# A change to a kernel

A Trainium2 kernel in raw Bass. Each change is traced through the code before it is run; then its result is given, and at the end why.

## The inputs

From the reference program:

~~~python
D_MODEL = 1024
BATCH = 1
SEQ = 256
DEPTH = 1
DEC_BATCH = 8
DEC_SEQ = 16
PAST_LEN = 256
CHUNK = 64
META = 16
HEAD_DIM = 64
MIX_WIDTH = D_MODEL
FOX_WIDTH = MIX_WIDTH // 2
FOX_HEADS = FOX_WIDTH // HEAD_DIM
DIFF_WIDTH = MIX_WIDTH - FOX_WIDTH
DIFF_HEADS = DIFF_WIDTH // (2 * HEAD_DIM)
N_IN = 3 * FOX_WIDTH + FOX_HEADS + 3 * DIFF_WIDTH
SPLITS = [int(i) for i in np.cumsum([FOX_WIDTH, FOX_WIDTH, FOX_WIDTH, FOX_HEADS, DIFF_WIDTH, DIFF_WIDTH, DIFF_WIDTH])[:-1]]
ROPE_THETA = 10000.0
Q_BLOCK = 128
N_EXPERTS = 32
TOP_K = 4
D_FF = D_MODEL
SWIGLU_LIMIT = 7.0
SWIGLU_ALPHA = 1.702
MOE_BLOCK = 128
RMS_EPS = 1e-6
FORGET_BIAS_INIT = 3.0
GAIN_NOISE = 0.01
LAMBDA_STD = 0.1
ROUTER_BIAS_STD = 0.01
BIAS_STD = 0.01
kernel_name = 'fox_diff_hybrid_stream_step'
F32 = jnp.float32
_drawn_inputs = setup_inputs
def setup_inputs(seed: int = 0) -> dict:
    key = jax.random.key(seed)
    ks = iter(jax.random.split(key, 32))
    def normal(shape, scale=1.0):
        return scale * jax.random.normal(next(ks), shape, F32)
    def gain(shape):
        return 1.0 + GAIN_NOISE * normal(shape)
    return {
        'x_prompt': normal((BATCH, SEQ, D_MODEL)),
        'x_sample': normal((DEC_BATCH, DEC_SEQ, D_MODEL)),
        'cache_fox_k': normal((DEPTH, DEC_BATCH, PAST_LEN, FOX_HEADS, HEAD_DIM)),
        'cache_fox_v': normal((DEPTH, DEC_BATCH, PAST_LEN, FOX_HEADS, HEAD_DIM)),
        'cache_fox_logf': jax.nn.log_sigmoid(FORGET_BIAS_INIT + normal((DEPTH, DEC_BATCH, PAST_LEN, FOX_HEADS))),
        'cache_diff_k': normal((DEPTH, DEC_BATCH, PAST_LEN, DIFF_HEADS, 2 * HEAD_DIM)),
        'cache_diff_v': normal((DEPTH, DEC_BATCH, PAST_LEN, DIFF_HEADS, 2 * HEAD_DIM)),
        'meta_tokens': normal((META, D_MODEL)),
        'attn_norm': gain((DEPTH, D_MODEL)),
        'w_in': normal((DEPTH, D_MODEL, N_IN), D_MODEL ** -0.5),
        'b_forget': FORGET_BIAS_INIT + normal((DEPTH, FOX_HEADS), 0.1),
        'fox_q_norm': gain((DEPTH, HEAD_DIM)),
        'fox_k_norm': gain((DEPTH, HEAD_DIM)),
        'diff_q_norm': gain((DEPTH, HEAD_DIM)),
        'diff_k_norm': gain((DEPTH, HEAD_DIM)),
        'lambda_q1': normal((DEPTH, HEAD_DIM), LAMBDA_STD),
        'lambda_k1': normal((DEPTH, HEAD_DIM), LAMBDA_STD),
        'lambda_q2': normal((DEPTH, HEAD_DIM), LAMBDA_STD),
        'lambda_k2': normal((DEPTH, HEAD_DIM), LAMBDA_STD),
        'diff_out_norm': gain((DEPTH, 2 * HEAD_DIM)),
        'w_out': normal((DEPTH, MIX_WIDTH, D_MODEL), MIX_WIDTH ** -0.5),
        'ffn_norm': gain((DEPTH, D_MODEL)),
        'w_router': normal((DEPTH, D_MODEL, N_EXPERTS), D_MODEL ** -0.5),
        'b_router': normal((DEPTH, N_EXPERTS), ROUTER_BIAS_STD),
        'w_gate_up': normal((DEPTH, N_EXPERTS, D_MODEL, 2 * D_FF), D_MODEL ** -0.5),
        'b_gate_up': normal((DEPTH, N_EXPERTS, 2 * D_FF), BIAS_STD),
        'w_down': normal((DEPTH, N_EXPERTS, D_FF, D_MODEL), D_FF ** -0.5),
        'b_down': normal((DEPTH, N_EXPERTS, D_MODEL), BIAS_STD),
    }
def setup_inputs(seed=0):
    import zlib
    import numpy as np
    out = dict(_drawn_inputs(seed))
    spreads = {}
    factors = {'fox_q_norm': 8.0,
     'fox_k_norm': 5.135,
     'diff_k_norm': 3.351,
     'b_gate_up': 8.0,
     'b_down': 8.0}
    for name, (base, spread) in spreads.items():
        noise = np.random.default_rng([zlib.crc32(name.encode()), seed]).standard_normal(out[name].shape)
        drawn = base * np.exp(spread * noise) if base else spread * noise
        out[name] = __import__('jax').numpy.asarray(drawn.astype(out[name].dtype))
    for name, factor in factors.items():
        out[name] = (out[name] * factor).astype(out[name].dtype)
    return out
~~~

## The kernel

This version passes the check below. Parts that the changes do not touch are left out, as marked.

~~~python
import concourse.bass as bass
from concourse import mybir
from contextlib import ExitStack
F32 = mybir.dt.float32
I32 = mybir.dt.int32
U32 = mybir.dt.uint32
ACT = mybir.ActivationFunctionType
ALU = mybir.AluOpType
AX = mybir.AxisListType
D = 1024
META, SEQ, BATCH_D, NEW, PAST = 16, 256, 8, 16, 256
HD = 64
FOX_H, DIFF_H = 8, 4
W = 512
E, TOPK, FF = 32, 4, 1024
P = 128
KC = D // P
EPS = 1e-6
# ... lines 19 to 21 left out
NTOK = META + SEQ + P
NKEY_P = META + SEQ
NKEY_S = META + PAST + NEW
SLOTS = 64
PAIRS = E // 2
CHUNKS_OVER = 3 * P // SLOTS - 1
PIECES = 12
RING = 8
# ... lines 30 to 42 left out
    c["eye4"] = np.tile(np.eye(E), (4, 1))
# ... lines 44 to 47 left out
    before = ((i[:, None] < i[None, :]) * 1.0).astype(np.float32)
    c["ones"] = np.ones((P, P))
    c["iota"] = np.tile(np.arange(64.0), (P, 1))
# ... lines 51 to 72 left out
def build(nc, io, out):
    ctx = ExitStack()
    with ctx:
        arena_t = ctx.enter_context(nc.sbuf_tensor("arena", [P, 53200], F32))
        arena = arena_t[:, :]
        psum = ctx.enter_context(nc.psum_tensor("psum", [P, 8 * 512], F32))
        banks = [psum[:, 512 * i:512 * (i + 1)] for i in range(8)]
        def sem(name):
            return ctx.enter_context(nc.semaphore(name))
        def at(off, n):
            return arena[:, off:off + n]
        def at3(off, a, b):
            return at(off, a * b).rearrange("p (a b) -> p a b", a=a)
# ... lines 86 to 90 left out
        C = {}
# ... lines 92 to 101 left out
        gcol = at(take(20), 20)
# ... lines 103 to 111 left out
        stat = at(take(48), 48)
        xeps = stat[:, 36:40]
        nc0 = take(NKEY_P)
        hnT = at3(take(8 * NTOK), 8, NTOK)
        hn0 = cur - 8 * NTOK
        oT = at3(hn0, 8, 3 * P)
        o_rows = at(hn0 + 8 * 3 * P, P)
        a0 = cur
# ... lines 120 to 154 left out
        x2n = at3(a0 + 3072, 3, D)
        XT = [at3(a0 + 6144 + 1024 * i, 8, P) for i in range(2)]
        w_rt = at3(a0 + 7168, 8, E)
        XTr = [XT[0], at3(a0 + 8192, 8, P), XT[0]]
        tg, tl, sg, ta = [[at(a0 + 8192 + 512 * j + 256 * i, 256) for i in range(2)] for j in range(4)]
        act = at(a0 + 10240, FF)
        act_rows = act.rearrange("s (q p) -> s p q", q=8)
        actT = at3(a0 + 11264, 8, P)
        rows = at(a0 + 12288, D)
        gT = at(a0 + 13312, 384)
# ... lines 165 to 170 stand in the diff
        GT = at3(lf0 + 96, 3, E)
        M = at3(lf0 + 192, 3, E)
        pRK = [at3(hn0 + 2336 + 16 * i, 3, 2) for i in range(2)]
        pG = [at3(hn0 + 2336 + 16 * i + 8, 3, 2) for i in range(2)]
        pO = at(hn0 + 2368, 1)
# ... lines 176 to 182 stand in the diff
        junk2 = act
        ident = C["ident"]
        s_const, s_rot, s_small, s_wff = sem("s_const"), sem("s_rot"), sem("s_small"), sem("s_wff")
        s_ident, s_win0b, s_bff, wff_zero = sem("s_ident"), sem("s_win0b"), sem("s_bff"), sem("wff_zero")
        ff_copied, ffn_done, ncp_done, x_scale = sem("ff_copied"), sem("ffn_done"), sem("ncp_done"), sem("x_scale")
        s_gains = sem("s_gains")
        s_gx = sem("s_gx")
        s_vec, o_turned, o_copied, h_done = sem("s_vec"), sem("o_turned"), sem("o_copied"), sem("h_done")
        actT_done, actT_a, actT_v, down_done, rows_a, rows_v = [sem(n) for n in
            ("actT_done", "actT_a", "actT_v", "down_done", "rows_a", "rows_v")]
        s_x = [sem(f"s_x{t}") for t in range(4)]
        s_win = [sem(f"s_win{b}") for b in range(6)]
        s_wout = sem("s_wout")
        ring_in = [sem(f"ring_in{i}") for i in range(RING)]
        s_ck, s_cv = [sem("s_ck0"), sem("s_ck1")], [sem("s_cv0"), sem("s_cv1")]
# ... lines 198 to 202 left out
        s_bef, bs_ready = sem("s_bef"), sem("bs_ready")
        bias_done, bias_kept, chunk_kept = sem("bias_done"), sem("bias_kept"), sem("chunk_kept")
        gates_ready, selg_ready, h_rc = sem("gates_ready"), sem("selg_ready"), sem("h_rc")
        cum_done, ncs_ready, lfT_done = sem("cum_done"), sem("ncs_ready"), sem("lfT_done")
        s_yout = sem("s_yout")
        v_step, a_step, g_step = sem("v_step"), sem("a_step"), sem("g_step")
        sq_done, ms_done, rt_done, xn_done = sem("sq_done"), sem("ms_done"), sem("rt_done"), sem("xn_done")
        vec_T, gcol_done, xT_done, hnT_a, hnT_v = sem("vec_T"), sem("gcol_done"), sem("xT_done"), sem("hnT_a"), sem("hnT_v")
        z_done, z_sq, z_ms, z_rt, z_read, z_out, z_copied = [sem(n) for n in
            ("z_done", "z_sq", "z_ms", "z_rt", "z_read", "z_out", "z_copied")]
        z_scaled, z_T, zT_copied, ff_done = sem("z_scaled"), sem("z_T"), sem("zT_copied"), sem("ff_done")
        gain_ready, zero_ready, meta_v = sem("gain_ready"), sem("zero_ready"), sem("meta_v")
        lg_v, lg_a, lf_ready, lam_v, lam_a, comb_ready = [sem(n) for n in
            ("lg_v", "lg_a", "lf_ready", "lam_v", "lam_a", "comb_ready")]
        kc_T, kc_v, kc_a, kc_g = sem("kc_T"), sem("kc_v"), sem("kc_a"), sem("kc_g")
        scored, maxed, exped, normed, turned, turn_copied, mixed, mix_copied = [sem(n) for n in
            ("scored", "maxed", "exped", "normed", "turned", "turn_copied", "mixed", "mix_copied")]
        o_sq, o_ms, o_rt = sem("o_sq"), sem("o_ms"), sem("o_rt")
# ... lines 221 to 227 stand in the diff
            ("glu_ready", "sig_ready", "act_ready", "scat_done")]
        e_step, p_step = sem("e_step"), sem("p_step")
        BLOCKS = [(512, "k", 0), (1024, "v", 0), (2056, "k", 1), (0, "q", 0), (1544, "q", 1), (2568, "v", 1)]
# ... lines 231 to 252 left out
        def free_zo(eng, u, o):
            before = o_before(u, o % 2)
# ... lines 255 to 274 left out
            return att[i]["where"] == "s" or att[i]["g"] == 1
        rows_no = {i: n for n, i in enumerate(i for i in range(NA) if by_rows(i))}
# ... lines 277 to 282 stand in the diff
        assert [units[u][0] for u in (11, 12)] == [3, 4]
        def masked(x, a):
# ... lines 285 to 324 left out
        def _(sp):
# ... lines 326 to 416 left out
            for b in range(2, BATCH_D + 2):
# ... lines 418 to 422 left out
                    load_cache(b - 2, "v")
                    load_v3(b - 2)
# ... lines 425 to 430 stand in the diff
            sp.dma_start(y[:, 2], io["x_sample"].rearrange("b i n -> (b i) n")).then_inc(s_xr, 16)
            sp.wait_ge(mixed, NA)
            sp.dma_start(w_rt, io["w_router"][0].rearrange("(k p) e -> p k e", p=P)).then_inc(s_wrt, 16)
# ... lines 434 to 440 stand in the diff
                sp.dma_start(bdn2[E * hf:E * (hf + 1)], io["b_down"][0, :, 512 * hf:512 * (hf + 1)]).then_inc(s_bdn, 16)
            for n_ in (6, 7):
                sp.dma_start(piece_slot(n_ + LEAD - RING), piece_src(0, n_)).then_inc(ring_in[n_ + LEAD - RING], 16)
            def refill(it, j):
                q = (j + RING) % (2 * PIECES)
                sp.wait_ge(piece_done, it * (2 * PIECES) + (j + 1))
                pair = it * 2 + (2 if j + RING >= 2 * PIECES else 0) + q // PIECES
                s = (q + LEAD) % RING
                sp.dma_start(piece_slot(s), piece_src(pair, q % PIECES)).then_inc(ring_in[s], 16)
# ... lines 450 to 458 left out
            for hf in range(2):
                cols = slice(512 * hf, 512 * hf + 512)
# ... lines 461 to 477 left out
        def _(g_):
            steps = [0]
            def link(ins):
                steps[0] += 1
                ins.then_inc(g_step, 1)
                g_.wait_ge(g_step, steps[0])
# ... lines 484 to 509 left out
                last = nc.gpsimd.tensor_copy(TD[qt][:, META + P * qt:META + P * (qt + 1)], C["chunk"])
# ... lines 511 to 528 left out
            def inverse_root(i):
                n = rms_no[i]
                ms, r = stat[:, 2 + n % 2:3 + n % 2], stat[:, 4 + n % 2:5 + n % 2]
                g_.wait_ge(o_sq, n + 1)
                nc.gpsimd.tensor_scalar(ms, stat[:, n % 2:n % 2 + 1], 1.0 / (2 * HD), EPS, ALU.mult, ALU.add
                                        ).then_inc(o_ms, 1)
                g_.wait_ge(o_ms, n + 1)
                if n >= 2:
                    g_.wait_ge(o_copied, rows_no[[j for j in rms_no if rms_no[j] == n - 2][0]] + 1)
                nc.gpsimd.tensor_tensor(r, ms, stat[:, 44:45], ALU.pow).then_inc(o_rt, 1)
            for i in range(-3, NA + 3):
                if 0 <= i + 3 < NA and att[i + 3]["where"] == "s":
# ... lines 541 to 547 stand in the diff
                    ins.then_inc(p_step, 1)
                    g_.wait_ge(p_step, at_(n0[0]))
                    nc.gpsimd.tensor_tensor(stat[:, 42:43], stat[:, 43:44], stat[:, 43:44], ALU.add)
                lk(nc.gpsimd.tensor_copy(pRK[u], RK[:, :, bass.ds(pair * 2, 2)]))
# ... lines 552 to 575 stand in the diff
                    build_sel(u, it * 2 + (u + 2), lambda c, u=u: it * 4 + (4 + 2 * u + c))
            def over(p, r, at_):
                g_.wait_ge(piece_done, at_(PIECES, 0))
                build_sel(0, p, lambda c: at_(4, c - 32), r)
            g_.wait_ge(gate_done, 4)
            over_blocks(g_, over)
        @block.scalar
        def _(ac):
            steps = [0]
            def link(ins):
                steps[0] += 1
                ins.then_inc(a_step, 1)
                ac.wait_ge(a_step, steps[0])
# ... lines 589 to 596 left out
            def hn_evac(t):
                r0, n = TILES[t]
                ac.wait_ge(xT_done, X_ORDER.index(t) + 1)
                for k in range(4):
                    last = nc.scalar.activation(hnT[:, k, r0:r0 + n], banks[2 * t][:, P * k:P * k + n], ACT.Copy,
                                                scale=gcol[:, k:k + 1])
# ... lines 603 to 688 left out
            def exps(i):
# ... lines 690 to 694 left out
                if x["where"] == "p":
                    for a in range(2):
                        last = nc.scalar.activation(probs2[i % 3][:, a, 0:x["nk"]], probs2[i % 3][:, a, 0:x["nk"]], ACT.Exp,
                                                    scale=-1.0, bias=stat[:, 12 + c + a:13 + c + a],
                                                    accum_out=stat[:, 18 + c + a:19 + c + a])
# ... lines 700 to 722 left out
            def square_rows(i):
# ... lines 724 to 729 left out
                nc.scalar.activation(osq, banks[6 + i % 2][:, 0:P], ACT.Square,
                                     accum_out=stat[:, n % 2:n % 2 + 1]).then_inc(o_sq, 1)
            for i in range(-2, NA + 2):
# ... lines 733 to 741 left out
                    turn_evac(i)
                if i - 1 in rms_no:
# ... lines 744 to 785 stand in the diff
                    last = nc.scalar.activation(XT[u][:, k], banks[6][:, P * k:P * (k + 1)], ACT.Copy,
                                                scale=gcol_x[:, k:k + 1])
                last.then_inc(xg_a, 1)
            def pair(at_, u, next_at=None):
                for n in range(4):
                    ac.wait_ge(glu_ready, at_(4, n + 1))
                    nc.scalar.activation(sg[n % 2], tg[n % 2], ACT.Sigmoid, scale=1.702).then_inc(sig_ready, 1)
# ... lines 793 to 795 left out
                nc.scalar.activation(actT[:, 0:4], banks[4].rearrange("p (c s) -> p c s", c=4), ACT.Copy).then_inc(actT_a, 1)
                ac.wait_ge(selT_done, at_(1, 1))
                nc.scalar.activation(gT, banks[3][:, 0:384], ACT.Copy).then_inc(selT_copied, 1)
                ac.wait_ge(down_done, at_(1, 1))
# ... lines 800 to 805 stand in the diff
                pair(at_, 0)
                ac.wait_ge(s_yout, at_(48, 64 + 48 - 48 * PAIRS))
                nc.scalar.activation(stat[:, 40:41], stat[:, 20:21], ACT.Copy)
            over_blocks(ac, over)
        @block.vector
        def _(ve):
            steps = [0]
            def link(ins):
                steps[0] += 1
                ins.then_inc(v_step, 1)
                ve.wait_ge(v_step, steps[0])
# ... lines 817 to 826 left out
            def x_scales(n_, c):
                cols = slice(c[0], c[-1] + 1)
# ... lines 829 to 1013 left out
            def o_evac(i):
# ... lines 1015 to 1021 left out
                cols = slice(SEQ + NEW * x["b"], SEQ + NEW * (x["b"] + 1))
                Ov = turned_.rearrange("p (j i q) -> p j i q", j=4, i=2)
                if x["g"] == 0:
                    for i2 in range(2):
                        half = slice(64 * i2, 64 * i2 + 64)
                        ins = nc.vector.tensor_copy(oT[half, 0:4, cols], Ov[half, :, i2, :])
                else:
                    ins = nc.vector.tensor_scalar(oT[:, 4:8, cols], Ov[:, :, 0, :], gcol[:, 16:17], None, ALU.mult)
# ... lines 1030 to 1048 left out
            def residual(n):
                t, hf = n // 2, n % 2
                ve.wait_ge(o_done, n + 1)
                cols = slice(512 * hf, 512 * hf + 512)
                nc.vector.tensor_tensor(y[:, t, cols], banks[4 + n % 2], y[:, t, cols], ALU.add).then_inc(y_added, 1)
# ... lines 1054 to 1135 stand in the diff
                                                 ALU.is_gt))
                link(nc.vector.tensor_tensor_scan(ovo[0:1, 0:80], ovf[0:1], ovf[0:1], 0.0, ALU.add, ALU.bypass))
                link(nc.vector.tensor_copy(OVI[0:1, 160:161], ovo[0:1, 79:80]))
# ... lines 1139 to 1141 left out
            def gathered(at_, u):
                ve.wait_ge(xg_done, at_(2, 2))
# ... lines 1144 to 1146 left out
                last.then_inc(xg_v, 1)
            def pair(at_, u, next_at=None):
# ... lines 1149 to 1180 left out
                for n in range(6):
                    t, hf = n // 2, n % 2
                    cols = slice(512 * hf, 512 * hf + 512)
                    ve.wait_ge(scat_done, at_(6, n + 1))
# ... lines 1185 to 1190 stand in the diff
                gathered(at_, 0)
                ve.wait_ge(s_yout, at_(48, 64 - 48 * PAIRS))
                pair(at_, 0)
            over_blocks(ve, over)
        @block.tensor
        def _(pe):
            mm = nc.tensor.matmul
            pe.wait_ge(s_ident, 16)
            pe.wait_ge(s_vec, 48)
            nc.tensor.transpose(banks[0][:, 480:497], vecs[0:17], ident[0:17, 0:17]).then_inc(vec_T, 1)
# ... lines 1201 to 1224 left out
            def gate_cumulate():
                pe.wait_ge(lf_ready, 1)
                R, later = banks[6][0:8], C["cumul"][:, P:P + 1]
                mm(R[:, 0:META], lf[0:META, 0], C["cumul"][0:META, 0:META], start=True, stop=False, skip_group_check=True)
                mm(R[:, META:NKEY_P], lf[0:META, 0], later[0:META].to_broadcast([META, SEQ]), start=True, stop=False,
                   skip_group_check=True)
                mm(R[:, META:META + P], lf[:, 1], C["cumul"][:, 0:P], start=False, stop=False, skip_group_check=True)
                mm(R[:, META + P:NKEY_P], lf[:, 1], later.to_broadcast([P, P]), start=False, stop=False,
                   skip_group_check=True)
                mm(R[:, META + P:NKEY_P], lf[:, 2], C["cumul"][:, 0:P], start=False, stop=True,
                   skip_group_check=True).then_inc(ncp_done, 1)
# ... lines 1236 to 1383 left out
            def mix(i):
# ... lines 1385 to 1390 left out
                if x["where"] == "p":
# ... lines 1392 to 1395 left out
                    for n_, (c, n, place) in enumerate(tiles):
                        first, final = n_ == 0, n_ == len(tiles) - 1
# ... lines 1398 to 1417 left out
            def turn_out(i):
                pe.wait_ge(o_copied, rows_no[i] + 1)
                nc.tensor.transpose(banks[6 + i % 2][:, 256:384], o_rows, ident).then_inc(o_turned, 1)
            def cum_cached():
# ... lines 1422 to 1424 left out
                R = banks[4][0:64]
                mm(R[:, 0:NKEY_S], lf_new[0:META + NEW].rearrange("p b h -> p (b h)"), C["cumul_s"][0:META + NEW, :],
                   start=True, stop=False, skip_group_check=True)
                for t in range(2):
                    w = lf_cache[:, t].rearrange("p b h -> p (b h)")
                    mm(R[:, P * t:P * (t + 1)], w, C["cumul"][:, 0:P], start=False, stop=False, skip_group_check=True)
                    later = C["cumul"][:, P:P + 1]
                    if t == 0:
                        mm(R[:, P:PAST], w, later.to_broadcast([P, P]), start=False, stop=False, skip_group_check=True)
# ... lines 1434 to 1444 stand in the diff
                last.then_inc(o_done, 1)
            for i in range(-2, NA + 2):
# ... lines 1447 to 1458 left out
                if i == NA:
                    pe.wait_ge(mix_copied, copy_no[NP - 1])
                    pe.wait_ge(s_wout, 64)
                    project_out(0)
                if i == NA + 1:
# ... lines 1464 to 1506 stand in the diff
                pe.wait_ge(sel_ready, at_(1, 1))
                for k in range(8):
                    for t in range(3):
                        last = mm(banks[6 + k // 4][:, P * (k % 4):P * (k % 4 + 1)], x2n[:, t, P * k:P * (k + 1)],
                                  sel[u][:, t], start=(t == 0), stop=(t == 2))
# ... lines 1512 to 1524 stand in the diff
                        for x in range(2):
                            half = slice(SLOTS * x, SLOTS * (x + 1))
                            c0 = 2 * FF * (k % 2) + 512 * n
                            last = mm(banks[n][half], XT[u][:, k, half], piece_slot(s[x])[:, c0:c0 + 512],
                                      start=False, stop=(k == 7), skip_group_check=True)
# ... lines 1530 to 1536 left out
                for hf in range(2):
                    grp = slice(E * hf, E * (hf + 1))
                    mm(banks[hf], own_e[u][grp], bdn2[grp], start=True, stop=False, skip_group_check=True)
                pe.wait_ge(y_added, at_(6, Y_BASE))
                pe.wait_ge(act_ready, at_(4, 4))
                for c in range(8):
                    last = nc.tensor.transpose(banks[4 + c // 4][:, P * (c % 4):P * (c % 4 + 1)],
# ... lines 1544 to 1549 stand in the diff
                pe.wait_ge(actT_a, at_(1, 1))
                for i in range(2):
# ... lines 1552 to 1554 left out
                    for hf in range(2):
# ... lines 1556 to 1566 left out
                for n in range(6):
                    t, hf = n // 2, n % 2
# ... lines 1569 to 1572 left out
                    else:
                        pe.wait_ge(y_added, at_(6, Y_BASE + n - 1))
                    mm(banks[4 + n % 2], gT[:, P * t:P * (t + 1)], rows[:, 512 * hf:512 * hf + 512],
                       start=True, stop=True).then_inc(scat_done, 1)
            def main(it, u, at_, nx):
                def arrived(r):
                    q = PIECES * u + r
                    s = (q + LEAD) % RING
# ... lines 1581 to 1588 stand in the diff
                    s, uses, use = over_slot(r)
                    before_ = 16 * PAIRS * PIECES // RING
                    pe.wait_ge(ring_in[s], at_(16 * uses, before_ + 16 * (use + 1) - PAIRS * 16 * uses))
                    return s
                pe.wait_ge(y_added, at_(6, Y_BASE))
                gather(at_, 0)
# ... lines 1595 to 1606 left out
def kernel(**inputs):
# ... lines 1608 to 1611 left out
    arrays, io, out = {}, {}, {}
    consts, rot, before = constants()
    for name, a in [(n, inputs[n]) for n in _INS] + [("consts", consts), ("rot", rot), ("before", before)]:
        a = np.ascontiguousarray(a)
        arrays[f"in_{name}"] = a
        io[name] = nc.dram_tensor(f"in_{name}", a.shape, mybir.dt.from_np(a.dtype), kind="ExternalInput").ap()
# ... lines 1618 to 1622 left out
~~~

## The check

Each version is built for the chip and then run in the instruction-level simulator with its race detector on. The run must end, and the outputs must be finite and agree with the reference within bounds. A version can fail by a data race, a semaphore race, a deadlock, NaN or inf, wrong values, a read of memory that it has not written, or a refusal by the build. The simulator fills memory that was never written with NaN and refuses most reads of bytes that still belong to an earlier tile.

## Change 1, to the kernel above

~~~diff
--- before.py
+++ after.py
@@ -165,6 +165,8 @@
         sel = [at3(a0 + 13696 + 768 * i, 3, P) for i in range(2)]
         selg = [at3(a0 + 13696 + 768 * i + 384, 3, P) for i in range(2)]
         rt = at(a0 + 11264, 512)
+        EQ = [at3(a0 + 12288 + P * t, E, TOPK) for t in range(3)]
+        EG = at3(a0 + 12288 + 3 * P, E, TOPK)
         bgu4 = at(hn0, 512)
         bdn2 = at(hn0 + 512, 512)
         RK = at3(lf0, 3, E)
@@ -176,7 +178,7 @@
         OVI = at(hn0 + 2370, 164).bitcast(I32)
         IDX = at(hn0 + 2536, 8).bitcast(U32)
         own_e = [at(hn0 + 2544 + 128 * i, P) for i in range(2)]
-        before = at(hn0 + 2800, P)
+        before, places = C["causal"], C["chunk"][:, 0:SLOTS]
         ovf = at(hn0 + 2928, 80)
         ovo = at(hn0 + 3008, 80)
         ovm = at(hn0 + 3088, 16)
@@ -221,7 +223,8 @@
         o_done, y_added, h_sq, h_ms, h_rt, h_n = [sem(n) for n in ("o_done", "y_added", "h_sq", "h_ms", "h_rt", "h_n")]
         h_T, hT_a, hT_v, logit_done, top_done, gate_done, route_done = [sem(n) for n in
             ("h_T", "hT_a", "hT_v", "logit_done", "top_done", "gate_done", "route_done")]
-        rank_done, table_done = sem("rank_done"), sem("table_done")
+        rank_done, table_done, first_table, p_first = [sem(n) for n in ("rank_done", "table_done", "first_table", "p_first")]
+        last_sel, own_ready, total_read, places_ready = [sem(n) for n in ("last_sel", "own_ready", "total_read", "places_ready")]
         sel_ready, selT_done, selT_copied, xg_done, xg_a, xg_v, piece_done = [sem(n) for n in
             ("sel_ready", "selT_done", "selT_copied", "xg_done", "xg_a", "xg_v", "piece_done")]
         glu_ready, sig_ready, act_ready, scat_done = [sem(n) for n in
@@ -277,6 +280,9 @@
         rms_no = {i: n for n, i in enumerate(i for i in range(NA) if att[i]["g"] == 1)}
         copies = [j for i in range(NA + 3) for j in (i - 3, i - 1) if 0 <= j < NA and by_rows(j) == (j == i - 3)]
         copy_no = {j: n + 1 for n, j in enumerate(copies)}
+        def turned_row(k):
+            c = P * (k % 2 + 2 * (k // 4))
+            return banks[k // 2 % 2][:, c:c + P]
         def S_pair(i):
             return psum[:, 1024 * (i % 2):1024 * (i % 2 + 1)].rearrange("p (a n) -> p a n", a=2)
         TABLE_AT = {12: 0, 13: 1, 14: 2, meta0 + 4: 3}
@@ -425,6 +431,7 @@
                 if b in (4, 5):
                     s = {4: 5, 5: 3}[b]
                     sp.dma_start(piece_slot(s), piece_src(0, s - LEAD)).then_inc(ring_in[s], 16)
+            sp.dma_start(before, io["before"][:, :]).then_inc(s_bef, 16)
             sp.wait_ge(scored, NA)
             for t in range(2):
                 sp.dma_start(y[:, t], io["x_prompt"][0, P * t:P * (t + 1), :]).then_inc(s_xr, 16)
@@ -434,7 +441,6 @@
             for n_ in (4, 5):
                 sp.dma_start(piece_slot(n_ + LEAD), piece_src(0, n_)).then_inc(ring_in[n_ + LEAD], 16)
             sp.wait_ge(o_done, 6)
-            sp.dma_start(before, io["before"][:, :]).then_inc(s_bef, 16)
             for n in range(4):
                 sp.dma_start(bgu4[E * n:E * (n + 1)], io["b_gate_up"][0, :, 512 * n:512 * (n + 1)]).then_inc(s_bgu, 16)
             for hf in range(2):
@@ -541,7 +547,30 @@
                     keys(att[i + 3]["s"])
                 if i - 1 in rms_no:
                     inverse_root(i - 1)
-            def build_sel(u, pair, at_, r=None):
+            def inverse(t):
+                ms = stat[:, 20 + t:21 + t]
+                g_.wait_ge(h_sq, t + 1 + (t == 2))
+                if t == 2:
+                    nc.gpsimd.tensor_tensor(ms, ms, stat[:, 46:47], ALU.add).then_inc(h_ms, 1)
+                    g_.wait_ge(h_ms, 3)
+                nc.gpsimd.tensor_scalar(ms, ms, 1.0 / D, EPS, ALU.mult, ALU.add).then_inc(h_ms, 1)
+                g_.wait_ge(h_ms, t + 1 + (t == 2))
+                nc.gpsimd.tensor_tensor(stat[:, 24 + t:25 + t], ms, stat[:, 44:45], ALU.pow).then_inc(h_rc, 1)
+            def first_two():
+                pr = pRK[0][:, 0:2]
+                g_.wait_ge(first_table, 1)
+                nc.gpsimd.tensor_copy(pr, RK[:, 0:2, 0:2]).then_inc(p_first, 1)
+                g_.wait_ge(p_first, 1)
+                for t in range(2):
+                    for x in range(2):
+                        last = nc.gpsimd.tensor_scalar(sel[0][:, t, SLOTS * x:SLOTS * (x + 1)], places,
+                                                       pr[:, t, x:x + 1], None, ALU.is_equal)
+                last.then_inc(sel_ready, 1)
+            def own_rows(u, pair):
+                nc.gpsimd.tensor_copy(own_e[u].rearrange("p (x s) -> p x s", x=2),
+                                      C["eye4"][:, bass.ds(pair * 2, 2)].unsqueeze(2).to_broadcast([P, 2, SLOTS])
+                                      ).then_inc(own_ready, 1)
+            def build_sel(u, pair, at_, r=None, first=False):
                 n0 = [0]
                 def lk(ins):
                     n0[0] += 1
@@ -552,24 +581,32 @@
                 if r is not None:
                     lk(nc.gpsimd.tensor_copy(pO, C["offs"][:, bass.ds(r + 1, 1)]))
                     lk(nc.gpsimd.tensor_scalar(pRK[u], pRK[u], pO, None, ALU.subtract))
-                for t in range(3):
-                    for x in range(2):
-                        cols = slice(SLOTS * x, SLOTS * (x + 1))
-                        last = nc.gpsimd.tensor_scalar(sel[u][:, t, cols], C["iota"], pRK[u][:, t, x:x + 1], None, ALU.is_equal)
-                last.then_inc(sel_ready, 1)
-                nc.gpsimd.tensor_copy(own_e[u].rearrange("p (x s) -> p x s", x=2),
-                                      C["eye4"][:, bass.ds(pair * 2, 2)].unsqueeze(2).to_broadcast([P, 2, SLOTS]))
+                if not first:
+                    for t in range(3):
+                        for x in range(2):
+                            cols = slice(SLOTS * x, SLOTS * (x + 1))
+                            last = nc.gpsimd.tensor_scalar(sel[u][:, t, cols], places, pRK[u][:, t, x:x + 1], None,
+                                                           ALU.is_equal)
+                    last.then_inc(sel_ready, 1)
+                    own_rows(u, pair)
                 g_.wait_ge(gates_ready, 1)
                 lk(nc.gpsimd.tensor_copy(pG[u], GT[:, :, bass.ds(pair * 2, 2)]))
                 for t in range(3):
                     for x in range(2):
                         cols = slice(SLOTS * x, SLOTS * (x + 1))
-                        last = nc.gpsimd.tensor_scalar(selg[u][:, t, cols], C["iota"], pRK[u][:, t, x:x + 1],
+                        last = nc.gpsimd.tensor_scalar(selg[u][:, t, cols], places, pRK[u][:, t, x:x + 1],
                                                        pG[u][:, t, x:x + 1], ALU.is_equal, ALU.mult)
                 last.then_inc(selg_ready, 1)
+            nc.gpsimd.tensor_scalar(places, C["iota"], 1.0, None, ALU.add).then_inc(places_ready, 1)
+            inverse(0)
+            inverse(1)
+            g_.wait_ge(places_ready, 1)
+            first_two()
+            own_rows(0, 0)
+            inverse(2)
             g_.wait_ge(table_done, 1)
-            for u in range(2):
-                build_sel(u, u, lambda c, u=u: 2 * u + c)
+            build_sel(0, 0, lambda c: c, first=True)
+            build_sel(1, 1, lambda c: 2 + c)
             with g_.Fori(0, PAIRS // 2 - 1) as it:
                 for u in range(2):
                     g_.wait_ge(piece_done, it * (2 * PIECES) + (u * PIECES + 9))
@@ -744,42 +781,40 @@
                     square_rows(i - 1)
             def square(t):
                 ac.wait_ge(y_added, 2 * t + 2)
-                link(nc.scalar.activation(junk2, y[:, t], ACT.Square, accum_out=stat[:, 20 + t:21 + t]))
-                nc.scalar.activation(stat[:, 40:41], stat[:, 20:21], ACT.Copy).then_inc(h_sq, 1)
-            def root(t):
-                ac.wait_ge(h_ms, t + 1)
-                nc.scalar.activation(stat[:, 24 + t:25 + t], stat[:, 20 + t:21 + t], ACT.Sqrt).then_inc(h_rt, 1)
+                nc.scalar.activation(junk2, y[:, t], ACT.Square, accum_out=stat[:, 20 + t:21 + t]).then_inc(h_sq, 1)
+            def square_half(hf):
+                ac.wait_ge(y_added, 5 + hf)
+                c = (22, 46)[hf]
+                nc.scalar.activation(junk2[:, 0:512], y[:, 2, 512 * hf:512 * hf + 512], ACT.Square,
+                                     accum_out=stat[:, c:c + 1]).then_inc(h_sq, 1)
             def scale(t):
                 ac.wait_ge(h_rc, t + 1)
                 nc.scalar.activation(x2n[:, t].rearrange("s (k p) -> s p k", k=8), y[:, t].rearrange("s (p k) -> s p k", k=8),
                                      ACT.Copy, scale=stat[:, 24 + t:25 + t]).then_inc(h_n, 1)
-            def hT_evac(t):
-                ac.wait_ge(h_T, t + 1)
+            def hT_evac(t, ks=(0, 1, 4, 5)):
+                ac.wait_ge(h_T, t + 1 + (ks[0] == 4))
                 if t == 2:
                     ac.wait_ge(logit_done, 1)
-                for k in range(4):
-                    last = nc.scalar.activation(XTr[t][:, k], banks[0][:, P * k:P * (k + 1)], ACT.Copy,
-                                                scale=gcol[:, 8 + k:9 + k])
+                for k in ks:
+                    last = nc.scalar.activation(XTr[t][:, k], turned_row(k), ACT.Copy, scale=gcol[:, 8 + k:9 + k])
                 last.then_inc(hT_a, 1)
             def gates(t):
                 ac.wait_ge(top_done, t + 1)
                 nc.scalar.activation(rt[:, 64 + 16 * t:68 + 16 * t], rt[:, 16 * t:16 * t + 4], ACT.Exp,
                                      bias=stat[:, 28 + t:29 + t], accum_out=stat[:, 32 + t:33 + t]).then_inc(gate_done, 1)
             square(0)
-            root(0)
             hT_evac(0)
             scale(0)
             square(1)
-            root(1)
+            hT_evac(1)
             gates(0)
-            hT_evac(1)
             scale(1)
-            square(2)
-            hT_evac(2)
-            root(2)
+            square_half(0)
+            hT_evac(2, (0, 1))
+            gates(1)
+            square_half(1)
+            hT_evac(2, (4, 5))
             scale(2)
-            gates(1)
-            gates(2)
             def gathered(at_, u):
                 ac.wait_ge(xg_done, at_(2, 1))
                 for k in range(4):
@@ -800,6 +835,7 @@
                 nc.scalar.activation(rows[:, 0:512], banks[0], ACT.Copy).then_inc(rows_a, 1)
             ac.wait_ge(s_gx, 16)
             gathered(lambda k, c: c, 0)
+            gates(2)
             run_pairs(ac, lambda it, u, at_, nx: pair(at_, u, nx))
             def over(p, r, at_):
                 gathered(at_, 0)
@@ -1054,82 +1090,66 @@
             ve.wait_ge(s_xr, 48)
             residual(0)
             residual(1)
-            def mean(t):
-                ve.wait_ge(h_sq, t + 1)
-                nc.vector.tensor_scalar(stat[:, 20 + t:21 + t], stat[:, 20 + t:21 + t], 1.0 / D, EPS, ALU.mult, ALU.add
-                                        ).then_inc(h_ms, 1)
-            def hT_evac(t):
-                ve.wait_ge(h_T, t + 1)
+            def hT_evac(t, ks=(2, 3, 6, 7)):
+                ve.wait_ge(h_T, t + 1 + (ks[0] == 6))
                 if t == 2:
                     ve.wait_ge(logit_done, 1)
-                for k in range(4):
-                    last = nc.vector.tensor_scalar(XTr[t][:, 4 + k], banks[1][:, P * k:P * (k + 1)],
-                                                   gcol[:, 12 + k:13 + k], None, ALU.mult)
+                for k in ks:
+                    last = nc.vector.tensor_scalar(XTr[t][:, k], turned_row(k), gcol[:, 8 + k:9 + k], None, ALU.mult)
                 last.then_inc(hT_v, 1)
-            def invert(t):
-                ve.wait_ge(h_rt, t + 1)
-                nc.vector.reciprocal(stat[:, 24 + t:25 + t], stat[:, 24 + t:25 + t]).then_inc(h_rc, 1)
-                ve.wait_ge(h_rc, t + 1)
             def route(t):
                 L = rt[:, 128 + 32 * t:160 + 32 * t]
                 m8 = rt[:, 16 * t:16 * t + 8]
                 ix = rt[:, 16 * t + 8:16 * t + 16]
+                ve.wait_ge(h_rc, t + 1)
                 ve.wait_ge(logit_done, t + 1)
-                link(nc.vector.scalar_tensor_tensor(out=L, in0=banks[(2, 6, 7)[t]][:, 0:32], scalar=stat[:, 24 + t:25 + t],
+                link(nc.vector.scalar_tensor_tensor(out=L, in0=banks[(2, 6, 3)[t]][:, 0:32], scalar=stat[:, 24 + t:25 + t],
                                                     in1=b_rt, op0=ALU.mult, op1=ALU.add))
                 link(nc.vector.max(m8, L))
                 nc.vector.tensor_scalar(stat[:, 28 + t:29 + t], m8[:, 0:1], -1.0, None, ALU.mult).then_inc(top_done, 1)
                 link(nc.vector.max_index(IDX, m8, L))
                 link(nc.vector.tensor_copy(ix, IDX))
-                link(nc.vector.tensor_scalar(M[:, t], C["iota"][:, 0:E], ix[:, 0:1], None, ALU.is_equal))
-                for j in range(1, TOPK):
-                    ins = nc.vector.scalar_tensor_tensor(out=M[:, t], in0=C["iota"][:, 0:E], scalar=ix[:, j:j + 1],
-                                                         in1=M[:, t], op0=ALU.is_equal, op1=ALU.add)
-                    if j < TOPK - 1:
-                        link(ins)
-                ins.then_inc(route_done, 1)
+                link(nc.vector.tensor_tensor(EQ[t], C["iota"][:, 0:E].unsqueeze(2).to_broadcast([P, E, TOPK]),
+                                             ix[:, 0:TOPK].unsqueeze(1).to_broadcast([P, E, TOPK]), ALU.is_equal))
+                nc.vector.tensor_reduce(M[:, t], EQ[t], AX.X, ALU.add).then_inc(route_done, 1)
             def gate(t):
-                ix = rt[:, 16 * t + 8:16 * t + 16]
                 g4 = rt[:, 64 + 16 * t:68 + 16 * t]
-                tmp = [rt[:, 256 + 32 * j:288 + 32 * j] for j in range(3)]
                 ve.wait_ge(gate_done, t + 1)
                 link(nc.vector.reciprocal(stat[:, 32 + t:33 + t], stat[:, 32 + t:33 + t]))
                 link(nc.vector.tensor_scalar(g4, g4, stat[:, 32 + t:33 + t], None, ALU.mult))
-                nc.vector.tensor_scalar(GT[:, t], C["iota"][:, 0:E], ix[:, 0:1], g4[:, 0:1], ALU.is_equal, ALU.mult)
-                for j in range(1, TOPK):
-                    ins = nc.vector.tensor_scalar(tmp[j - 1], C["iota"][:, 0:E], ix[:, j:j + 1], g4[:, j:j + 1],
-                                                  ALU.is_equal, ALU.mult)
-                link(ins)
-                for j in range(1, TOPK):
-                    link(nc.vector.tensor_tensor(GT[:, t], GT[:, t], tmp[j - 1], ALU.add))
+                link(nc.vector.tensor_tensor(EG, EQ[t], g4.unsqueeze(1).to_broadcast([P, E, TOPK]), ALU.mult))
+                link(nc.vector.tensor_reduce(GT[:, t], EG, AX.X, ALU.add))
+            def table(t, rank):
+                return nc.vector.scalar_tensor_tensor(out=RK[:, t], in0=rank, scalar=1.0, in1=M[:, t],
+                                                      op0=ALU.add, op1=ALU.mult)
             residual(2)
-            mean(0)
             hT_evac(0)
             residual(3)
-            invert(0)
-            mean(1)
             route(0)
+            hT_evac(1)
             gate(0)
             residual(4)
-            hT_evac(1)
-            invert(1)
+            route(1)
+            hT_evac(2, (2, 3))
+            gate(1)
+            ve.wait_ge(rank_done, 1)
+            table(0, banks[2][:, 4 * E:5 * E])
+            table(1, banks[2][:, 5 * E:6 * E]).then_inc(first_table, 1)
             residual(5)
-            hT_evac(2)
-            mean(2)
-            route(1)
-            invert(2)
+            hT_evac(2, (6, 7))
             route(2)
-            ve.wait_ge(rank_done, 1)
-            nc.vector.scalar_tensor_tensor(out=RK[:, 0], in0=banks[2][:, 0:E], scalar=1.0, in1=M[:, 0],
-                                           op0=ALU.add, op1=ALU.mult)
-            link(nc.vector.scalar_tensor_tensor(out=RK[:, 1:3], in0=banks[3][:, 0:2 * E].rearrange("p (t e) -> p t e", t=2),
-                                                scalar=1.0, in1=M[:, 1:3], op0=ALU.add, op1=ALU.mult))
-            nc.vector.tensor_scalar(RK, RK, -1.0, None, ALU.add).then_inc(table_done, 1)
-            link(nc.vector.tensor_reduce(ovm[0:1], banks[3][0:1, 2 * E:3 * E].rearrange("p (a b) -> p a b", b=2),
+            ve.wait_ge(rank_done, 2)
+            table(2, banks[2][:, 6 * E:7 * E]).then_inc(table_done, 1)
+            ve.wait_ge(table_done, 1)
+            ve.wait_ge(places_ready, 1)
+            for x in range(2):
+                last = nc.vector.tensor_scalar(sel[0][:, 2, SLOTS * x:SLOTS * (x + 1)], places, RK[:, 2, x:x + 1], None,
+                                               ALU.is_equal)
+            last.then_inc(last_sel, 1)
+            ve.wait_ge(rank_done, 3)
+            link(nc.vector.tensor_reduce(ovm[0:1], banks[2][0:1, 7 * E:8 * E].rearrange("p (a b) -> p a b", b=2),
                                          AX.X, ALU.max))
-            gate(1)
-            gate(2)
-            nc.vector.tensor_copy(stat[:, 9:10], stat[:, 8:9]).then_inc(gates_ready, 1)
+            nc.vector.tensor_copy(stat[:, 9:10], stat[:, 8:9]).then_inc(total_read, 1)
             def further_blocks():
                 for r in range(CHUNKS_OVER):
                     link(nc.vector.tensor_scalar(ovf[0:1, 16 * r:16 * r + 16], ovm[0:1], float(SLOTS * (r + 1)), None,
@@ -1185,6 +1205,8 @@
                     nc.vector.tensor_tensor(y[:, t, cols], banks[4 + n % 2], y[:, t, cols], ALU.add).then_inc(y_added, 1)
             ve.wait_ge(s_gx, 16)
             gathered(lambda k, c: c, 0)
+            gate(2)
+            nc.vector.tensor_copy(stat[:, 9:10], stat[:, 8:9]).then_inc(gates_ready, 1)
             further_blocks()
             run_pairs(ve, lambda it, u, at_, nx: pair(at_, u, nx))
             def over(p, r, at_):
@@ -1434,11 +1456,13 @@
                     last = mm(R[:, PAST + META:NKEY_S], w, later.to_broadcast([P, NEW]), start=False, stop=(t == 1),
                               skip_group_check=True)
                 last.then_inc(cum_done, 1)
-            def project_out(n):
+            def project_out(n, then={}):
                 t, hf = n // 2, n % 2
                 if n >= 2:
                     pe.wait_ge(y_added, n - 1)
                 for k in range(8):
+                    if k in then:
+                        then[k]()
                     wv = slot(k // 2).rearrange("p (k n) -> p k n", k=2)
                     last = mm(banks[4 + n % 2], oT[:, k, P * t:P * (t + 1)], wv[:, k % 2, 512 * hf:512 * hf + 512],
                               start=(k == 0), stop=(k == 7))
@@ -1464,43 +1488,61 @@
                     project_out(1)
                 if i - 2 in rows_no:
                     turn_out(i - 2)
-            def turn_rows(t):
-                pe.wait_ge(y_added, 2 * t + 2)
+            def turn_rows(t, ks=tuple(range(8))):
+                pe.wait_ge(y_added, 2 * t + 1 + (ks[-1] == 7))
                 if t >= 1:
                     pe.wait_ge(hT_a, t)
                     pe.wait_ge(hT_v, t)
-                for k in range(8):
-                    last = nc.tensor.transpose(banks[k // 4][:, P * (k % 4):P * (k % 4 + 1)],
-                                               y[:, t, P * k:P * (k + 1)], ident)
+                for k in ks:
+                    last = nc.tensor.transpose(turned_row(k), y[:, t, P * k:P * (k + 1)], ident)
                 last.then_inc(h_T, 1)
-            def logits(t):
-                pe.wait_ge(hT_a, t + 1)
-                pe.wait_ge(hT_v, t + 1)
+            def logits(t, ks=tuple(range(8))):
+                pe.wait_ge(hT_a, t + 1 + (ks[0] == 4))
+                pe.wait_ge(hT_v, t + 1 + (ks[0] == 4))
                 pe.wait_ge(s_wrt, 16)
-                for k in range(8):
-                    last = mm(banks[(2, 6, 7)[t]][:, 0:32], XTr[t][:, k], w_rt[:, k], start=(k == 0), stop=(k == 7))
-                last.then_inc(logit_done, 1)
+                for k in ks:
+                    last = mm(banks[(2, 6, 3)[t]][:, 0:32], XTr[t][:, k], w_rt[:, k], start=(k == 0), stop=(k == 7))
+                if k == 7:
+                    last.then_inc(logit_done, 1)
+            R = banks[2][:, 4 * E:8 * E]
+            def ranks_of_two():
+                pe.wait_ge(s_bef, 16)
+                pe.wait_ge(route_done, 2)
+                mm(R[:, 0:E], before, M[:, 0], start=True, stop=False, skip_group_check=True)
+                mm(R[:, E:4 * E], C["ones"], M[:, 0:1].to_broadcast([P, 3, E]), start=True, stop=False, skip_group_check=True)
+                mm(R[:, E:2 * E], before, M[:, 1], start=False, stop=False, skip_group_check=True).then_inc(rank_done, 1)
+            def ranks_of_last():
+                pe.wait_ge(first_table, 1)
+                mm(R[:, 2 * E:4 * E], C["ones"], M[:, 1:2].to_broadcast([P, 2, E]), start=False, stop=False,
+                   skip_group_check=True)
+                pe.wait_ge(route_done, 3)
+                mm(R[:, 2 * E:3 * E], before, M[:, 2], start=False, stop=False, skip_group_check=True).then_inc(rank_done, 1)
+                mm(R[:, 3 * E:4 * E], C["ones"], M[:, 2], start=False, stop=True, skip_group_check=True).then_inc(rank_done, 1)
+            def gather_first(t, ks):
+                pe.wait_ge(h_n, t + 1)
+                pe.wait_ge(last_sel if t == 2 else sel_ready, 1)
+                for k in ks:
+                    last = mm(banks[6 + k // 4][:, P * (k % 4):P * (k % 4 + 1)], x2n[:, t, P * k:P * (k + 1)], sel[0][:, t],
+                              start=(t == 0), stop=(t == 2), skip_group_check=True)
+                    if t == 2 and k % 4 == 3:
+                        last.then_inc(xg_done, 1)
             project_out(2)
             turn_rows(0)
             project_out(3)
             logits(0)
             pe.wait_ge(mix_copied, NA)
-            project_out(4)
-            turn_rows(1)
-            project_out(5)
+            project_out(4, {4: lambda: turn_rows(1)})
             logits(1)
-            turn_rows(2)
-            logits(2)
-            R = banks[3]
-            pe.wait_ge(s_bef, 16)
-            pe.wait_ge(route_done, 2)
-            mm(banks[2][:, 0:E], before, M[:, 0], start=True, stop=True)
-            mm(R[:, 0:3 * E], C["ones"], M[:, 0:1].to_broadcast([P, 3, E]), start=True, stop=False, skip_group_check=True)
-            mm(R[:, 0:E], before, M[:, 1], start=False, stop=False, skip_group_check=True)
-            mm(R[:, E:3 * E], C["ones"], M[:, 1:2].to_broadcast([P, 2, E]), start=False, stop=False, skip_group_check=True)
-            pe.wait_ge(route_done, 3)
-            mm(R[:, E:2 * E], before, M[:, 2], start=False, stop=False, skip_group_check=True)
-            mm(R[:, 2 * E:3 * E], C["ones"], M[:, 2], start=False, stop=True, skip_group_check=True).then_inc(rank_done, 1)
+            project_out(5, {4: lambda: turn_rows(2, (0, 1, 2, 3)), 6: ranks_of_two})
+            logits(2, (0, 1, 2, 3))
+            turn_rows(2, (4, 5, 6, 7))
+            gather_first(0, (0, 1, 2, 3))
+            logits(2, (4, 5, 6, 7))
+            gather_first(0, (4, 5, 6, 7))
+            gather_first(1, range(8))
+            ranks_of_last()
+            gather_first(2, range(8))
+            pe.wait_ge(total_read, 1)
             pe.wait_ge(s_bgu, 64)
             pe.wait_ge(s_bdn, 32)
             def gather(at_, u):
@@ -1512,13 +1554,14 @@
                     if k % 4 == 3:
                         last.then_inc(xg_done, 1)
             def pair(at_, u, arrived, next_at=None):
-                pe.wait_ge(selg_ready, at_(1, 1))
+                pe.wait_ge(own_ready, at_(1, 1))
                 for n in range(4):
                     grp = slice(E * n, E * (n + 1))
                     mm(banks[n], own_e[u][grp], bgu4[grp], start=True, stop=False, skip_group_check=True)
                 pe.wait_ge(xg_a, at_(1, 1))
-                pe.wait_ge(xg_v, at_(1, 1))
                 for k in range(8):
+                    if k == 4:
+                        pe.wait_ge(xg_v, at_(1, 1))
                     if k % 2 == 0:
                         s = [arrived(k + x) for x in range(2)]
                     for n in range(4):
@@ -1544,6 +1587,7 @@
                                                act[:, P * c:P * (c + 1)], ident)
                     if c % 4 == 3:
                         last.then_inc(actT_done, 1)
+                pe.wait_ge(selg_ready, at_(1, 1))
                 for t in range(3):
                     last = nc.tensor.transpose(banks[3][:, P * t:P * (t + 1)], selg[u][:, t], ident)
                 last.then_inc(selT_done, 1)
@@ -1581,8 +1625,6 @@
                     pe.wait_ge(ring_in[s], it * (16 * 3) + 16 * (q // RING + 1))
                     return s
                 pair(at_, u, arrived, nx)
-            pe.wait_ge(h_n, 3)
-            gather(lambda k, c: c, 0)
             run_pairs(pe, main)
             def over(p, r_, at_):
                 def arrived(r):
~~~

### Trace

1. The hunks in order:
- EQ[0..2], EG: a0+12288..12800, inside `rows` (12288..13312).
- `before` becomes C["causal"]; `places` becomes C["chunk"][:, 0:64].
- New semaphores: first_table, p_first, last_sel, own_ready, total_read, places_ready.
- `turned_row`: banks 0 and 1.
- SP: the `before` DMA moves ahead of `scored`.
- Pool: `inverse`, `first_two`, `own_rows`, and `build_sel` with `first`.
- Scalar: `square`, `square_half` (stat 22, 46), split `hT_evac`, gates reordered.
- Vector: split `hT_evac`; `route`/`gate` through EQ/EG; `table`; sel[0] for t=2; gate(2) moved later.
- PE: `project_out(then)`, split turns and logits, ranks in bank 2 columns 128..255, `gather_first` in banks 6 and 7; selg wait moved; first `gather` dropped.

2. EQ/EG. E*TOPK = 128 floats, so 3*128 + 128 = 512, inside the 1024 of `rows`. Could Scalar's `rows[:, 0:512]` overwrite EQ[2] before gate(2)? That write waits down_done of pair 0, which depends on Vector's pair work, issued after gate(2), whose last step is linked. The dependence closes it.

3. Constants. `before` overwrites C["causal"] once the cache loop has run, and `places` overwrites half of C["chunk"]. The last attention reader of C["causal"] is in lines left out, as are the waits inside that loop. Nothing printed shows a violation. The one printed reader of C["chunk"] is an earlier Pool `tensor_copy`, and `g_.wait_ge(o_ms, n + 1)` in `inverse_root`, on a later Pool instruction, stands between it and the write. `before` is read after `pe.wait_ge(s_bef, 16)`.

4. The +1 shift. RK is now (rank+1)*M: unselected 0, selected 1 and up. `places` is iota+1, 1..64. Pair 0 compares 0 against 1..64: no hit. Overflow subtracts offs, as before, so both sides have moved by one and unselected entries fall below 1 still. Consistent.

5. Norm counts. h_sq: square(0) 1, square(1) 2, halves 3 and 4; `inverse` waits 1, 2, then `t + 1 + (t == 2)` = 4. h_ms goes 1, 2, then add 3 with wait 3, scale 4 with wait 4. h_rc goes 1, 2, 3. `stat[:, 44:45]` as power exponent is already used by `inverse_root`. Other users of stat 46 are not printed.

6. Is there a cycle?
- PE: project_out(4) at k=4 runs turn_rows(1), needing y_added 4, from residual(3), needing o_done 4: already issued.
- project_out(5) at k=4 needs y_added 5, from residual(4) on o_done 5.
- k=6 needs route_done 2, from route(1) on logit_done 2, issued before project_out(5).
- Vector's gate(0) needs gates(0), behind Scalar's hT_evac(1) on h_T 2, which PE gives inside project_out(4).
- gate(1) needs gates(1), behind square_half(0) and hT_evac(2,(0,1)): y_added 5 and h_T 3, both available.
- gate(2) follows `gathered`, and selg_ready is now awaited only after act_ready; gates_ready needs no later PE work. No cycle.

7. Banks 0/1. Does turn_rows(2,(4..7)) write bank 0 while Scalar reads columns 0..255? Its own wait is only hT_a 2, but `logits(2, (0, 1, 2, 3))` stands before it on PE and waits hT_a and hT_v 3. Closed by that line. Likewise logits(2,(4..7)) waits 4. The t=2 XT buffer is XT[0], guarded by logit_done 1.

8. Bank 6 before gather. Route(1) reads logits from bank 6 columns 0..31. gather_first(0) waits sel_ready 1, from first_two on first_table, which Vector gives after route(1). Bank 2: ranks_of_two waits route_done 2, after route(0)'s read; ranks_of_last waits first_table 1, after table(0) and table(1).

9. Bank 2 at the end. `mm(R[:, 2 * E:3 * E], ...).then_inc(rank_done, 1)` makes rank_done 2, and the next PE instruction writes `R[:, 3 * E:4 * E]`, same bank, same quadrants. Vector, released by `ve.wait_ge(rank_done, 2)`, reads `banks[2][:, 6 * E:7 * E]`. Nothing orders that read against the fourth matmul. The Trainium skill's page on PSUM says a TensorE write and a VectorE read in one bank and quadrant collide even at disjoint columns. The bytes differ; on a chip, whether it bites depends on overlap of one short matmul with the start of the read. Possible fault.

10. Written bits in the rank group. R[0:E] has start=True, then R[E:4E] start=True, which clears R[0:E]'s bits; R[0:E] is never added to again. Later adds touch only E..4E, whose bits stay set. Sound.

11. Now `gather_first`: `mm(banks[6 + k // 4][:, P * (k % 4):P * (k % 4 + 1)], ..., start=(t == 0), stop=(t == 2), skip_group_check=True)`. The removed `gather` ran t inside k, so each 128-column group finished before the next start. Here t is outermost. By hand for bank 6, t=0:
- k=0: start clears the bank's bits, writes columns 0..127, sets their bits.
- k=1: start clears the whole bank, columns 0..127 included, and sets 128..255.
- k=2: clears again, sets 256..383.
- k=3: clears again, sets 384..511.

Data stands in all four, but only 384..511 hold set bits. Bank 7 with k=4..7 ends alike.

12. Then t=1, start False: k=0 finds columns 0..127 clear, so it overwrites instead of adding; so do k=1 and k=2; k=3 adds. t=2 adds everywhere. The same page states that a first-matmul flag clears the entire 2 KiB bank over the written quadrants, so a second open group there loses its partial sum, with no error. Does another writer of banks 6 or 7 restore the bits between t=0 and t=1? Only logits(2,(4..7)) in bank 3 and further gather_first calls stand between. No.

13. Effect. For pair 0 the contribution of tokens 0..127 is lost from chunks k = 0, 1, 2, 4, 5, 6. Slots of experts 0 and 1 that hold those tokens get zeros there (sel columns are zero for t=1, 2), finite. With four of 32 experts per token, roughly 16 tokens per expert meet this. Their expert outputs, computed from a quarter of the features, are scattered into y. The group check that might have objected is switched off by `skip_group_check=True`.

14. Remaining counts: xg_done rises twice at t=2 (k=3, 7); own_ready and sel_ready rise once per pair; `first=True` keeps two p_step steps. These agree.

15. Weighing: the lost partial sums occur on every schedule; the bank 2 overlap of step 9 is possible and ranks second, being a collision a detector might report earlier. The unseen readers of C["causal"] rank below. The forecast is finite but wrong output for tokens of the first 128 rows routed to experts 0 and 1.

Verdict before the run: it gives wrong values (chance of passing: 6 in 100).

### Result

The version failed with a data race.

~~~text
RaceCondition: Single-core race (core 0)
WRITE(arena) without proper synchronization with prior op READ(arena) which is PE instruction #998, but this WRITE is only synchronized with PE instructions through #997.
Prior Instruction I-4797 :  PE Matmult out=[dt.float32@psum_set+2560:[[4096, 128], [1, 512]]] in=[dt.float32@arena_set+6656:[[53200, 128], [1, 512]], dt.float32@arena_set+37186:[[53200, 128], [1, 128]]] start_tensor_calc=False stop_tensor_calc=False tile_size=(128, 128) tile_position=(0, 0) 
Current Instruction I-852 :  PL TensorCopy out=[dt.float32@arena_set+37170:[[53200, 128], [1, 128]]] in=[dt.float32@arena_set+32896:[[53200, 128], [1, 2], [0, 64]]]  update:S[own_ready]++1
~~~

## Trying a fix

The prior READ is PE #998: bank 5, stationary 37186. The current WRITE is Pool's own_e[0] at 37170, which is hn0+2544, so hn0 is 34626. The read starts at hn0+2560 = 384*6+256: oT k=6, t=2, in project_out(5). The change runs ranks_of_two before that k=6 matmul; rank_done, then first_table, releases Pool's own_rows(0, 0) and covers PE only through #997. Pool can wait for all of project_out(5). inverse(2) supplies this through o_done 6, y_added 6 and h_sq 4, so own_rows goes behind it, without a new wait. own_rows(1, 1) already follows table_done. Steps 9, 11 and 12 name two further faults: table(2) must wait for the fourth rank matmul, and gather_first may start each bank only once.

~~~diff
--- before.py
+++ after.py
@@ -603,6 +603,6 @@
             g_.wait_ge(places_ready, 1)
             first_two()
+            inverse(2)
             own_rows(0, 0)
-            inverse(2)
             g_.wait_ge(table_done, 1)
             build_sel(0, 0, lambda c: c, first=True)
@@ -1139,5 +1139,5 @@
             hT_evac(2, (6, 7))
             route(2)
-            ve.wait_ge(rank_done, 2)
+            ve.wait_ge(rank_done, 3)
             table(2, banks[2][:, 6 * E:7 * E]).then_inc(table_done, 1)
             ve.wait_ge(table_done, 1)
@@ -1524,5 +1524,5 @@
                 for k in ks:
                     last = mm(banks[6 + k // 4][:, P * (k % 4):P * (k % 4 + 1)], x2n[:, t, P * k:P * (k + 1)], sel[0][:, t],
-                              start=(t == 0), stop=(t == 2), skip_group_check=True)
+                              start=(t == 0 and k % 4 == 0), stop=(t == 2), skip_group_check=True)
                     if t == 2 and k % 4 == 3:
                         last.then_inc(xg_done, 1)
~~~

h_sq 4 orders the own_e[0] write after both remaining oT reads. own_ready keeps its count, and PE awaits it only in pair 0, so no cycle appears. rank_done 3 needs nothing from table(2). One start per bank clears its bits, so k=1, 2, 3 overwrite at t=0 and add later. The remaining risk is a left-out reader of C["causal"] or C["chunk"], or of the space under EQ or sel[0], which the early stop may have hidden. Chance of passing: 70 in 100.

The patched version passed the check.

The patched version passed, which bears out the race on `own_e[0]`. No run tested the other two hunks alone, and it was not run on a chip. It cures the fault. It gives up building `own_e[0]` before `inverse(2)`, and `table(2)` before the last rank matmul. That matmul, which the try calls the fourth, is the third of `ranks_of_last` and the sixth of the rank group; it writes the fourth block of `R`. The try's "PE awaits it only in pair 0" is false: `pe.wait_ge(own_ready, at_(1, 1))` stands in every pair.

## Why change 1 failed

The rule is in the Trainium skill's overview: engines are ordered only by semaphores. Before the change, the write stood in `build_sel` behind `table_done`, reached only after rank matmuls issued after `project_out(5)`.

On a chip, #998 follows #997 with no printed wait while the Pool write comes several hops later, so actual harm is unclear and not run.

The trace in hindsight. Step 6 wrote that `k=6 needs route_done 2` and looked only for cycles. It never asked what `ranks_of_two`, called before the k = 6 matmul, releases while `project_out(5)` still reads `oT`. No step visited the address of `own_e`; step 1 recorded `own_rows` without its bytes, and step 14 checked only its counts. The lines `oT = at3(hn0, 8, 3 * P)` and `at(hn0 + 2544 + 128 * i, P)` gave the overlap, and `g_.wait_ge(first_table, 1)` gave the early release.

The fault of steps 11 to 13 follows from the skill's bank-wide clearing rule, but the run stopped on the race, so its effect was not run. The patched version removes it with `start=(t == 0 and k % 4 == 0)`. The overlap of step 9 is also absent there, because `table(2)` now waits for `rank_done` 3. Step 9 found the right instruction but miscounted it as the fourth matmul. Step 15 ranked the wrong values first and had no entry for this SBUF overlap.

To carry over. When a change lets a write start earlier, by removing or replacing a wait ahead of it, compute the written bytes against the other views of the same arena. Then find the last earlier access to those bytes on each engine, read or write, and check that the waits ahead of the write cover its completion, especially when the increment is inserted inside the reader's loop.
